# A change to a kernel

A Trainium2 kernel in Tile. Each change is traced through the code before it is run; then its result is given, and at the end why.

## The reference

~~~python
import jax, jax.numpy as jnp
from jax import lax
import numpy as np
D_MODEL = 1024
BATCH = 1
SEQ = 2048
DEPTH = 1
HEAD_DIM = 64
N_HEADS = D_MODEL // HEAD_DIM
N_SB_HEADS = N_HEADS // 2
N_CA_HEADS = N_HEADS - N_SB_HEADS
D_SB = N_SB_HEADS * HEAD_DIM
D_CA = N_CA_HEADS * HEAD_DIM
D_IN = 3 * D_SB + 3 * D_CA
D_FF = 4 * D_MODEL
CHUNK = 64
LEFT_CHUNKS = 8
BAND = (LEFT_CHUNKS + 1) * CHUNK
REL_CLIP = 128
N_REL = 2 * REL_CLIP + 1
Q_BLOCK = 128
EPS = 1e-6
NEG_INF = -1e30
kernel_name = "hybrid_stickbreak_chunkrel_adaln_encoder"
def rmsnorm(x, g):
    xf = x.astype(jnp.float32)
    y = xf * lax.rsqrt(jnp.mean(xf * xf, axis=-1, keepdims=True) + EPS)
    return (y * g.astype(jnp.float32)).astype(x.dtype)
def stick_breaking_attention(q, k, v):
    B, S, H, d = q.shape
    scale = d ** -0.5
    outs = []
    for start in range(0, S, Q_BLOCK):
        end = start + Q_BLOCK
        qb = q[:, start:end]
        kb = k[:, :end]
        vb = v[:, :end]
        z = jnp.einsum('bqhd,bkhd->bhqk', qb, kb).astype(jnp.float32) * scale
        t_idx = start + jnp.arange(Q_BLOCK)[:, None]
        s_idx = jnp.arange(end)[None, :]
        strict = s_idx < t_idx
        log_beta = jax.nn.log_sigmoid(z)
        log_1m_beta = jnp.where(strict, jax.nn.log_sigmoid(-z), 0.0)
        suffix = lax.cumsum(log_1m_beta, axis=3, reverse=True) - log_1m_beta
        w = jnp.where(strict, jnp.exp(log_beta + suffix), 0.0)
        outs.append(jnp.einsum('bhqk,bkhd->bqhd', w.astype(v.dtype), vb))
    return jnp.concatenate(outs, axis=1)
def chunked_relpos_attention(q, k, v, rel_bias):
    B, S, H, d = q.shape
    nc = S // CHUNK
    pad = LEFT_CHUNKS * CHUNK
    kp = jnp.pad(k, ((0, 0), (pad, 0), (0, 0), (0, 0))).reshape(B, nc + LEFT_CHUNKS, CHUNK, H, d)
    vp = jnp.pad(v, ((0, 0), (pad, 0), (0, 0), (0, 0))).reshape(B, nc + LEFT_CHUNKS, CHUNK, H, d)
    k_band = jnp.concatenate([kp[:, i:i + nc] for i in range(LEFT_CHUNKS + 1)], axis=2)
    v_band = jnp.concatenate([vp[:, i:i + nc] for i in range(LEFT_CHUNKS + 1)], axis=2)
    qc = q.reshape(B, nc, CHUNK, H, d)
    s = jnp.einsum('bnqhd,bnkhd->bnhqk', qc, k_band).astype(jnp.float32) * (d ** -0.5)
    qi = jnp.arange(CHUNK)[:, None]
    kj = jnp.arange(BAND)[None, :]
    rel = qi + pad - kj
    rel_idx = jnp.clip(rel, -REL_CLIP, REL_CLIP) + REL_CLIP
    bias = rel_bias[:, rel_idx].astype(jnp.float32)
    s = s + bias[None, None]
    key_pos = jnp.arange(nc)[:, None] * CHUNK + kj - pad
    valid = key_pos >= 0
    s = jnp.where(valid[None, :, None, None, :], s, NEG_INF)
    p = jax.nn.softmax(s, axis=-1)
    out = jnp.einsum('bnhqk,bnkhd->bnqhd', p.astype(v.dtype), v_band)
    return out.reshape(B, S, H, d)
def setup_inputs(seed: int = 0) -> dict:
    key = jax.random.key(seed)
    ks = jax.random.split(key, 16)
    f32 = jnp.float32
    x = jax.random.normal(ks[0], (BATCH, SEQ, D_MODEL), f32)
    c = jax.random.normal(ks[1], (BATCH, D_MODEL), f32)
    g_norm1 = 1.0 + 0.01 * jax.random.normal(ks[2], (DEPTH, D_MODEL), f32)
    w_in = jax.random.normal(ks[3], (DEPTH, D_MODEL, D_IN), f32) * D_MODEL ** -0.5
    g_q = 1.0 + 0.01 * jax.random.normal(ks[4], (DEPTH, HEAD_DIM), f32)
    g_k = 1.0 + 0.01 * jax.random.normal(ks[5], (DEPTH, HEAD_DIM), f32)
    rel_bias = 0.1 * jax.random.normal(ks[6], (DEPTH, N_CA_HEADS, N_REL), f32)
    w_o = jax.random.normal(ks[7], (DEPTH, D_MODEL, D_MODEL), f32) * D_MODEL ** -0.5
    g_norm2 = 1.0 + 0.01 * jax.random.normal(ks[8], (DEPTH, D_MODEL), f32)
    w1 = jax.random.normal(ks[9], (DEPTH, D_MODEL, D_FF), f32) * D_MODEL ** -0.5
    w2 = jax.random.normal(ks[10], (DEPTH, D_FF, D_MODEL), f32) * D_FF ** -0.5
    w_ada = jax.random.normal(ks[11], (DEPTH, D_MODEL, 6 * D_MODEL), f32) * (0.5 * D_MODEL ** -0.5)
    b_ada = 0.01 * jax.random.normal(ks[12], (DEPTH, 6 * D_MODEL), f32)
    return {"x": x, "c": c, "g_norm1": g_norm1, "w_in": w_in, "g_q": g_q, "g_k": g_k,
            "rel_bias": rel_bias, "w_o": w_o, "g_norm2": g_norm2, "w1": w1, "w2": w2,
            "w_ada": w_ada, "b_ada": b_ada}
def reference(x, c, g_norm1, w_in, g_q, g_k, rel_bias, w_o, g_norm2, w1, w2, w_ada, b_ada):
    B, S, D = x.shape
    split_pts = [D_SB, 2 * D_SB, 3 * D_SB, 3 * D_SB + D_CA, 3 * D_SB + 2 * D_CA]
    c_act = jax.nn.silu(c)
    for l in range(DEPTH):
        mod = c_act @ w_ada[l] + b_ada[l]
        sh1, sc1, gt1, sh2, sc2, gt2 = [m[:, None, :] for m in jnp.split(mod, 6, axis=-1)]
        h = rmsnorm(x, g_norm1[l]) * (1.0 + sc1) + sh1
        proj = h @ w_in[l]
        q_sb, k_sb, v_sb, q_ca, k_ca, v_ca = jnp.split(proj, split_pts, axis=-1)
        hs = lambda t, n: t.reshape(B, S, n, HEAD_DIM)
        o_sb = stick_breaking_attention(hs(q_sb, N_SB_HEADS), hs(k_sb, N_SB_HEADS), hs(v_sb, N_SB_HEADS))
        q_ca = rmsnorm(hs(q_ca, N_CA_HEADS), g_q[l])
        k_ca = rmsnorm(hs(k_ca, N_CA_HEADS), g_k[l])
        o_ca = chunked_relpos_attention(q_ca, k_ca, hs(v_ca, N_CA_HEADS), rel_bias[l])
        mixed = jnp.concatenate([o_sb.reshape(B, S, D_SB), o_ca.reshape(B, S, D_CA)], axis=-1)
        x = x + gt1 * (mixed @ w_o[l])
        h = rmsnorm(x, g_norm2[l]) * (1.0 + sc2) + sh2
        x = x + gt2 * (jnp.square(jax.nn.relu(h @ w1[l])) @ w2[l])
    return x
_drawn_inputs = setup_inputs
def setup_inputs(seed=0):
    import zlib
    import numpy as np
    out = dict(_drawn_inputs(seed))
    spreads = {}
    factors = {'g_norm1': 8.0, 'g_q': 8.0, 'g_k': 8.0, 'rel_bias': 8.0, 'g_norm2': 8.0, 'b_ada': 3.443}
    for name, (base, spread) in spreads.items():
        noise = np.random.default_rng([zlib.crc32(name.encode()), seed]).standard_normal(out[name].shape)
        drawn = base * np.exp(spread * noise) if base else spread * noise
        out[name] = __import__('jax').numpy.asarray(drawn.astype(out[name].dtype))
    for name, factor in factors.items():
        out[name] = (out[name] * factor).astype(out[name].dtype)
    return out
~~~

## The kernel

This version passes the check below. Parts that the changes do not touch are left out, as marked.

~~~python
from contextlib import ExitStack
from itertools import product
import concourse.bass as bass
import concourse.tile as tile
from concourse import mybir
from concourse.masks import make_identity
from concourse._compat import with_exitstack
F32 = mybir.dt.float32
F32R = mybir.dt.float32r
BF16 = mybir.dt.bfloat16
AF = mybir.ActivationFunctionType
ALU = mybir.AluOpType
AX = mybir.AxisListType
PSUM = bass.MemoryType.PSUM
DRAM = bass.MemoryType.DRAM
P = 128
S = 2048
# ... lines 18 to 21 left out
KT = D // P
TB = 512
NTB = S // TB
CW = 256
# ... lines 26 to 36 left out
    def add(self, ticks, job):
        self.jobs.append([ticks, job])
# ... lines 39 to 49 left out
def encoder_kernel(ctx, tc, xT, c, g1, g2, w_in, gqk, bias, w_o, w1, w2, w_ada, b_ada, out):
    nc = tc.nc
    act, dve, pool, sp = nc.scalar, nc.vector, nc.gpsimd, nc.sync
    pe = Ordered(tc, nc.tensor)
    osp = Ordered(tc, nc.sync)
    WIN = 640
    cpool = ctx.enter_context(tc.tile_pool(name="cpool", bufs=1))
    dram = ctx.enter_context(tc.tile_pool(name="dram", bufs=1, space=DRAM))
    rp = ctx.enter_context(tc.tile_pool(name="rp", bufs=2))
    rows = {}
    hx = ctx.enter_context(ExitStack())
    hxp = hx.enter_context(tc.tile_pool(name="hxp", bufs=KT))
# ... lines 62 to 67 left out
    scr_x = scratch("scr_x", [P, TB], NTB, KT)
# ... lines 69 to 72 left out
    ident = cpool.tile([P, P], F32, name="ident")
    make_identity(nc, ident)
    identb = cpool.tile([P, P], BF16, name="identb")
    dve.tensor_copy(identb, ident)
# ... lines 77 to 91 left out
    bcol = cpool.tile([P, 6 * KT], F32, name="bcol")
    mod = cpool.tile([P, 6 * KT], F32, name="mod")
    aff = cpool.tile([P, 2, KT], F32, name="aff")
    cols = cpool.tile([P, 184], F32, name="cols")
    pool.memset(cols, 0.0)
    small = {t: [cols[:, 8 * (4 * i + j) : 8 * (4 * i + j) + 1] for j in range(4)] for i, t in enumerate(("m0", "m1", "l", "r"))}
    def column(tag):
        small[tag].append(small[tag].pop(0))
        return small[tag][-1]
    later = Later()
# ... lines 102 to 116 stand in the diff
            x = src(k)
            if k == 0:
                act.activation(acc, x, AF.Square)
                continue
            sq = pl.tile([P, TB], F32, tag="nsq", name=f"nsq{tg}_{k}")
            act.activation(sq, x, AF.Square)
            (eng or dve).tensor_tensor(acc, acc, sq, op=ALU.add)
        return acc
    def norm_rstd(pl, pp, acc, tg, meanwhile=None):
        pv = pp.tile([P, TB], F32, tag="ps", name=f"pv{tg}")
        for i in range(4):
            pe.matmul(pv[:, i : i + 1], acc[:, i * P : (i + 1) * P], ones[:, 0:1], start=True, stop=True)
        v = pl.tile([P, 4], F32, tag="nv", name=f"nv{tg}")
# ... lines 130 to 149 stand in the diff
        hi, lo = dst[k][:, 0, :], dst[k][:, 1, :]
        act.activation(x, x, AF.Identity, scale=a, bias=b)
        split(hi, lo, x)
    def mm3(ps, st_hi, st_lo, mv_hi, mv_lo, first, last, more=False):
        pe.matmul(ps, st_hi, mv_hi, start=first, stop=False, skip_group_check=more)
        pe.matmul(ps, st_hi, mv_lo, start=False, stop=False, skip_group_check=more)
        pe.matmul(ps, st_lo, mv_hi, start=False, stop=last, skip_group_check=more)
    def store_qk(kind, ca, ps, pl, pair, tb, nm, g=None):
        st = pl.tile([P, 2, TB], F32R, tag="st", name=f"st{nm}")
        if g is None:
            split(st[:, 0, :], st[:, 1, :], ps)
        else:
            act.activation(st[:, 0, :], ps, AF.Copy, scale=g)
            dve.scalar_tensor_tensor(st[:, 1, :], ps, g, st[:, 0, :].bitcast(F32), op0=ALU.mult, op1=ALU.subtract)
        at = (ca, tb, pair)
        sp.dma_start(scr_k[at].rearrange("l d t -> d l t") if kind else scr_q[at], st.bitcast(F32))
    def store_v(ca, ps, pl, hf, tb, t2, nm):
        sv = pl.tile([P, 2, 4, 2, HD], F32R, tag="st", name=f"sv{nm}")
        split(sv[:, :, :, 0, :], sv[:, :, :, 1, :], ps.rearrange("p (t h d) -> p t h d", t=2, d=HD))
        sp.dma_start(
# ... lines 170 to 178 stand in the diff
        return xr
    SBQK, CAQK, VALS = (2, 3, 0, 1), (6, 7, 8, 9), (4, 5, 10, 11)
    with ExitStack() as ph:
        adap = ph.enter_context(tc.tile_pool(name="adap", bufs=1))
        adaw = ph.enter_context(tc.tile_pool(name="adaw", bufs=4))
        xp = ph.enter_context(tc.tile_pool(name="xp", bufs=KT + 2))
        np_ = ph.enter_context(tc.tile_pool(name="np_", bufs=2))
        padn = ph.enter_context(tc.tile_pool(name="padn", bufs=1))
        padn.tile([P, 32], F32, tag="pad", name="padn")
# ... lines 188 to 195 stand in the diff
        def ada_column(j, wa):
            m = mod[:, j : j + 1]
            dve.tensor_tensor_reduce(cb, wa, cs, 1.0, bcol[:, j : j + 1], ALU.mult, ALU.add, m)
        behind = Later()
        norms = Later()
        def ada(j, q=sp):
            wa = adaw.tile([P, D], F32, tag="wa", name=f"wa{j}")
            q.dma_start(wa, w_ada[j * P : (j + 1) * P, :])
            behind.add(2, lambda: ada_column(j, wa))
        def affine(which):
            sc = mod[:, (3 * which + 1) * KT : (3 * which + 2) * KT]
            dve.scalar_tensor_tensor(aff[:, which, :], sc, 1.0, gcol[:, which, :], op0=ALU.add, op1=ALU.mult)
        def load_raw(half, piece, q=sp):
            wr = wp.tile([P, KT, CW], F32, tag="wr", name=f"wr{half}_{piece}")
            q.dma_start(wr, w_in[piece])
            return wr
        def load_w(half, piece, q=sp, wr=None):
            if wr is None:
                wr = load_raw(half, piece, q)
# ... lines 215 to 221 stand in the diff
        def keep_w(half, piece, wh, wl):
            if half in (0, 2) and piece not in CAQK:
                for l, w in enumerate((wh, wl)):
                    sp.dma_start(scr_w[piece,][:, :, l, :], w.bitcast(F32))
        def project(piece, tb, ht, wh, wl):
            grp, hf = divmod(piece, 2)
            kind, ca = grp % 3, grp // 3
            nm = f"{piece}_{tb}"
            if not ca and kind < 2:
                for n in range(2):
                    ps = pp.tile([P, TB], F32, tag="ps", name=f"pq{nm}_{n}")
                    cl = slice(n * P, (n + 1) * P)
                    for k in range(KT):
                        mm3(ps, wh[:, k, cl], wl[:, k, cl], ht[k][:, 0, :], ht[k][:, 1, :], k == 0, k == KT - 1)
# ... lines 236 to 240 left out
            for t2 in range(2):
                ps = pp.tile([P, TB], F32, tag="ps", name=f"pt{nm}_{t2}")
                for tt in range(2):
                    tl = slice((2 * t2 + tt) * P, (2 * t2 + tt + 1) * P)
                    for k in range(KT):
                        mm3(
                            ps[:, tt * CW : (tt + 1) * CW], ht[k][:, 0, tl], ht[k][:, 1, tl],
                            wh[:, k, :], wl[:, k, :], k == 0, k == KT - 1,
# ... lines 249 to 253 left out
                sq = np_.tile([P, TB], F32, tag="nsq", name=f"csq{nm}_{t2}")
                act.activation(sq, ps, AF.Square)
                v = np_.tile([P, NH], F32, tag="cv", name=f"cv{nm}_{t2}")
                dve.tensor_reduce(v, sq.rearrange("p (h d) -> p h d", d=HD), axis=AX.X, op=ALU.add)
                dve.tensor_scalar(v, v, 1.0 / HD, EPS, op0=ALU.mult, op1=ALU.add)
                y = np_.tile([P, NH], F32, tag="cy", name=f"cy{nm}_{t2}")
                t = np_.tile([P, NH], F32, tag="ct", name=f"ct{nm}_{t2}")
                rsqrt(y, v, t)
                dve.tensor_tensor(
                    qh[:, 2 * t2 : 2 * t2 + 2, :].rearrange("p t (h d) -> p (t h) d", d=HD),
                    ps.rearrange("p (e d) -> p e d", d=HD),
                    y.unsqueeze(2).to_broadcast([P, NH, HD]),
                    op=ALU.mult,
                )
                if t2 == 1:
                    def turn(n):
                        pt = pp.tile([P, TB], F32, tag="ps", name=f"px{nm}_{n}")
                        for i in range(4):
                            pe.transpose(pt[:, i * P : (i + 1) * P], qh[:, i, n * P : (n + 1) * P], ident)
# ... lines 273 to 278 left out
        def prepare_wo(n):
            raw = stp.tile([P, KT, P], F32, tag="bg", name=f"wo{n}", bufs=2)
            sp.dma_start(raw, w_o[n])
            def rest():
                hi = stp.tile([P, KT, P], F32R, tag="st", name=f"woh{n}")
                lo = stp.tile([P, KT, P], F32R, tag="st", name=f"wol{n}")
                split(hi, lo, raw)
                for l, w in enumerate((hi, lo)):
                    sp.dma_start(scr_wo[n,][:, l, :, :], w.bitcast(F32))
            behind.add(2, rest)
        def prepare_bias(h):
            b = stp.tile([P, WIN], F32, tag="bg", name=f"b{h}", bufs=2)
            sp.dma_start(b, bias[h])
            def rest():
                pool.memset(b[0:HD, WIN - HD :], NEG)
                pool.memset(b[HD:P, 0:HD], NEG)
                sp.dma_start(scr_b[h,], b)
            behind.add(2, rest)
        xts, hts, ws = {}, {}, {}
        def load_x(tb, q=sp):
            xts[tb] = []
            for k in range(KT):
# ... lines 301 to 322 stand in the diff
            hts[tb] = ht
            for k in range(KT):
                norm_apply(0, xts[tb][k], k, ht, np_, f"a{tb}")
        whole = {}
        def h_tile(tb):
            if tb % 2:
                return [hxp.tile([P, 2, TB], F32R, tag="hx", name=f"ht{tb}_{k}") for k in range(KT)]
            whole[tb] = hp.tile([P, KT, 2, TB], F32R, tag="hp", name=f"ht{tb}")
            return [whole[tb][:, k] for k in range(KT)]
        act, dve, pool = (Ordered(tc, e) for e in (act, dve, pool))
# ... lines 333 to 339 left out
        def load_first(k):
            if k % 2 == 0:
                wraw.append(wp.tile([P, 2, 3, CW], F32, tag="wr", name=f"wf{k}"))
# ... lines 343 to 346 left out
        def first_scale(k):
            g = gcol[:, 0, k : k + 1]
            act.activation(aff[:, 0, k : k + 1], mod[:, KT + k : KT + k + 1], AF.Identity, scale=g, bias=g)
        for k in range(2):
            load_first(k)
        acc = norm_sums(np_, lambda k: xts[3][k], "a3")
        act.activation(cg, cb, AF.Sigmoid)
        for i in range(2):
            dve.tensor_tensor(*(t[:, i * TB : (i + 1) * TB] for t in (cs, cg, cb)), op=ALU.mult)
# ... lines 356 to 362 stand in the diff
        wl2 = wp.tile([P, KT, CW], F32R, tag="wl", name="wl0_2")
        ws[2] = (wh2, wl2)
        pss = [pp.tile([P, TB], F32, tag="ps", name=f"pq{p}_3_{n}") for p in first for n in range(2)]
        def first_w(k):
            wr = wraw[k // 2][:, k % 2]
            split(wide[:, k, 0, :, :], wide[:, k, 1, :, :], wr[:, 0:2, :], pool)
            split(wh2[:, k, :], wl2[:, k, :], wr[:, 2, :], pool)
        def first_x(k):
# ... lines 371 to 378 stand in the diff
                load_first(k + 2)
            if k + 1 < KT:
# ... lines 381 to 387 stand in the diff
                first_x(k + 4)
            for m, p in enumerate(first):
                hi, lo = (wh2[:, k], wl2[:, k]) if p == 2 else (wide[:, k, 0, p], wide[:, k, 1, p])
                for n in range(2):
                    cl = slice(n * P, (n + 1) * P)
                    mm3(
                        pss[2 * m + n], hi[:, cl], lo[:, cl], hts[3][k][:, 0, :], hts[3][k][:, 1, :],
                        k == 0, k == KT - 1,
                    )
# ... lines 397 to 422 left out
        for n, (f, p, t) in enumerate(jobs):
            at = keys.index((f, p))
            for key in keys[at : at + 3]:
                if key not in wts and key not in raws:
                    raws[key] = load_raw(*key)
            for key in keys[at : at + (1 if n == 1 else 2)]:
                if key not in wts:
                    wts[key] = load_w(*key, wr=raws[key])
            if (f, p, t) == (0, 3, 2):
                norms.flush()
# ... lines 433 to 436 left out
            if (f, p, t) == (0, 10, 2):
                norms.flush()
# ... lines 439 to 441 left out
            if (f, p, t) == (1, 6, 1):
                norms.flush()
                end_norm(0, h_tile(0))
                sp.dma_start(scr_h, whole[0].bitcast(F32))
            for _ in project(p, t, hts[t], *wts[f, p]):
                behind.tick()
                norms.tick()
# ... lines 449 to 459 left out
    with ExitStack() as ph:
        kp0 = ph.enter_context(tc.tile_pool(name="kp0", bufs=3))
        owp = ph.enter_context(tc.tile_pool(name="owp", bufs=3))
        hx2 = ph.enter_context(tc.tile_pool(name="hx2", bufs=KT // 2))
        xrp = ph.enter_context(tc.tile_pool(name="xrp", bufs=3))
        fp = ph.enter_context(tc.tile_pool(name="fp", bufs=3))
        kp1 = ph.enter_context(tc.tile_pool(name="kp1", bufs=3))
        op = ph.enter_context(tc.tile_pool(name="op", bufs=2))
        pado = ph.enter_context(tc.tile_pool(name="pado", bufs=1))
        pado.tile([P, 80], F32, tag="pad", name="pado")
        zw = ph.enter_context(tc.tile_pool(name="zw", bufs=12))
        wtp = ph.enter_context(tc.tile_pool(name="wtp", bufs=4))
        zp = ph.enter_context(tc.tile_pool(name="zp", bufs=6))
        ppz = ph.enter_context(tc.tile_pool(name="ppz", bufs=4, space=PSUM))
        ppo = ph.enter_context(tc.tile_pool(name="ppo", bufs=2, space=PSUM))
        ppd = ph.enter_context(tc.tile_pool(name="ppd", bufs=2, space=PSUM))
# ... lines 476 to 500 left out
        def finish(u):
# ... lines 502 to 507 left out
            act.copy(tmp[r : r + HD, :], u.acc[q : q + HD, :])
# ... lines 509 to 511 left out
        def keep(u, o):
            os = op.tile([P, 2, TB], F32R, tag="os", name=f"os{u.nm}", bufs=1)
            split(os[:, 0, :], os[:, 1, :], o, pool)
            sp.dma_start(scr_m[u.g, u.ca * 4 + u.h // 2], os.bitcast(F32))
# ... lines 516 to 518 left out
        class Unit:
# ... lines 520 to 524 left out
            def transposes(self, j):
# ... lines 526 to 528 left out
                for qi in range(q0, q1):
                    pe.transpose(wt[:, qi * P : (qi + 1) * P], self.weights(qi, kb), ident)
                self.wt[j] = wt
            def parts(self, j):
# ... lines 533 to 535 left out
                wh = wtp.tile([P, TB], F32R, tag="wth", name=f"wth{nm}")
                wl = wtp.tile([P, TB], F32R, tag="wtl", name=f"wtl{nm}")
                cols = slice(q0 * P, q1 * P)
                split(wh[:, cols], wl[:, cols], wt[:, cols])
                self.wt[j] = (wh, wl, cols, kb)
            def values(self, j):
# ... lines 542 to 544 left out
                wh, wl, cols, kb = self.wt.pop(j)
                end = self.last and j == len(self.blocks) - 1
                pe.matmul(self.acc[:, cols], self.v[:, kb, :], wh[:, cols], start=self.first and j == 0, stop=False)
                pe.matmul(self.acc[:, cols], self.v[:, kb, :], wl[:, cols], start=False, stop=end)
                if end:
                    soon.append(lambda: finish(self))
        class SB(Unit):
# ... lines 552 to 568 left out
            def scores(self, qi):
# ... lines 570 to 573 left out
                qs = slice(qi * P, (qi + 1) * P)
# ... lines 575 to 578 left out
            def soft1(self, qi):
# ... lines 580 to 585 left out
                act.activation(b[:, :n], z[:, :n], AF.Sigmoid, scale=0.125)
                act.activation(z[:, :n], z[:, :n], AF.Sigmoid, scale=-0.125)
                before = ones[:, 0:1] if self.diag else self.carry[qi]
                pool.tensor_copy(pt[:, 0:1], before)
                dve.tensor_tensor_scan(
                    pt[:, 1 : n + 1], z[:, :n], zero.to_broadcast([P, n]), 1.0 if self.diag else before,
                    op0=ALU.mult, op1=ALU.add,
                )
                pool.tensor_tensor(b[:, :n], b[:, :n], pt[:, :n], op=ALU.mult)
# ... lines 595 to 601 left out
        class CA(Unit):
            ca = 1
            def __init__(self, h, g):
                super().__init__(h, g, True, True)
                self.weight = 0.9 * (1 if g < NTB - 1 else 0.55)
                self.nk = min(2 * TB, S - g * TB)
                order = [3] + [kb for kb in (4, 2, 1, 0, 5, 6, 7) if kb < self.nk // P]
                self.blocks = [(kb, max(0, kb - 4), min(4, kb + 1)) for kb in order]
            def load(self):
# ... lines 611 to 614 left out
                sp.dma_start(self.bt, scr_b[h,])
# ... lines 616 to 620 left out
            def scores(self, qi):
                nm = f"{self.nm}_{qi}"
                n, hn = self.size(qi)
                if qi == 0 and n > hn:
                    self.tails = ppz.tile([P, TB], F32, tag="z", name=f"ct{nm}")
                    for i in range(STEPS):
                        t = self.tails[:, i * P : (i + 1) * P]
                        ks = slice(i * P + TB, i * P + WIN)
                        for l in range(2):
                            pe.matmul(t, self.q[:, l, i * P : (i + 1) * P], self.k[:, ks], start=l == 0, stop=l == 1)
                self.z = z = ppz.tile([P, TB], F32, tag="z", name=f"cz{nm}")
                ks = slice(qi * P, qi * P + hn)
                for l in range(2):
                    pe.matmul(z[:, :hn], self.q[:, l, qi * P : (qi + 1) * P], self.k[:, ks], start=l == 0, stop=l == 1)
# ... lines 635 to 657 left out
            def soft2(self, qi):
# ... lines 659 to 663 left out
                act.activation(e[:, :n], self.s[:, :n], AF.Exp, bias=self.m, scale=-1.0, accum_out=l)
                self.ws.append(e)
                def scale():
                    dve.reciprocal(r, l)
                    pool.tensor_tensor(e[:, :n], e[:, :n], r.to_broadcast([P, n]), op=ALU.mult)
                first.append(scale)
# ... lines 670 to 673 left out
        class Filler:
            def __init__(self, make, *x):
                self.tiles = []
                self.gen = make(self, *x)
                self.src = next(self.gen)
            def fetch(self, n):
                while len(self.tiles) < n:
                    pl = (hx2, hxp, hxp)[turn[0] % 3]
                    turn[0] += 1
                    for k in range(len(self.tiles), len(self.tiles) + KT // 2):
                        t = pl.tile([P, 2, TB], F32R, tag="hx", name=f"fx{turn[0]}_{k}")
                        sp.dma_start(t.bitcast(F32), self.src(k))
                        self.tiles.append(t)
            def ahead(self):
                if self.src:
                    self.fetch(KT // 2)
            def moving(self):
                if self.src:
                    self.fetch(KT)
                return self.tiles
        def fill_qkv(self, tb, ht, pieces):
            self.tiles = ht or []
            yield None if ht else lambda k: scr_h[:, k]
            ht = self.moving()
            def load(piece, i):
                w = owp.tile([P, KT // 2, 2, CW], F32R, tag="ow", name=f"fw{tb}_{piece}_{i}")
                sp.dma_start(w.bitcast(F32), scr_w[piece,][:, i * 4 : i * 4 + 4, :, :])
# ... lines 701 to 703 left out
            for n, piece in enumerate(pieces):
                grp, hf = divmod(piece, 2)
                w, nxt = nxt, []
                for j in range(2):
# ... lines 708 to 712 left out
                    for tt in range(last + 1):
                        tl = slice((2 * j + tt) * P, (2 * j + tt + 1) * P)
# ... lines 715 to 734 left out
        def outproj(self, g):
            yield lambda k: scr_m[g, k]
            def load(n):
                w = owp.tile([P, 2, KT, P], F32R, tag="ow", name=f"ow{g}_{n}")
                sp.dma_start(w.bitcast(F32), scr_wo[n,])
# ... lines 740 to 743 left out
            for n in range(KT):
                w, xr = nxt
# ... lines 746 to 756 left out
                yield lambda n=n, ps=ps, xr=xr: finish_row(g, n, ps, xr)
        def finish_row(g, n, ps, xr):
            residual(g, n, ps, xr)
            if g < 2:
                return
            def square():
                sq = rows[g] if n == 0 else op.tile([P, TB], F32, tag="otmp", name=f"sq{g}_{n}")
                act.activation(sq, xr, AF.Square)
                if n:
                    soon.append(lambda: add(sq))
            def add(sq):
                pool.tensor_tensor(rows[g], rows[g], sq, op=ALU.add)
                if n == KT - 1:
                    later.add(3, second)
            def second():
                dg = norm_rstd(op, ppd, rows[g], f"m{g}")
                later.add(5, lambda: third(dg))
            def third(dg):
                pr = ppd.tile([P, TB], F32, tag="ps", name=f"prm{g}")
                for i in range(4):
                    pe.matmul(pr[:, i * P : (i + 1) * P], ones, dg[:, i, :], start=True, stop=True)
                later.add(1, lambda: dve.tensor_copy(rows[g], pr))
# ... lines 779 to 782 left out
        STEPS = 4
# ... lines 784 to 790 left out
        filler = [Filler(fill_qkv, 1, hts[1], (2, 3, 0, 1, 10, 11)), Filler(fill_qkv, 0, None, (2, 3, 0, 1, 4, 5, 10, 11))]
# ... lines 792 to 796 left out
        def fill(part):
# ... lines 798 to 801 left out
            while credit >= 1 and filler and not rest:
                got = next(filler[0].gen, None)
                if got is None:
# ... lines 805 to 816 left out
        def force(f):
# ... lines 818 to 820 left out
            return got is not None
# ... lines 822 to 840 left out
        ldq = sp
        act, dve, pool = (Ordered(tc, e) for e in (act, dve, pool))
        steps = [(u, st) for u in units for st in range(STEPS)]
        units[0].scores(0)
        for i in range(len(steps) + LAG):
# ... lines 846 to 851 left out
            front, fs = steps[i] if i < len(steps) else (None, 0)
            back, bs = steps[i - LAG] if i >= LAG else (None, 0)
# ... lines 854 to 856 left out
            if back is not None:
# ... lines 858 to 861 left out
            if front is not None:
# ... lines 863 to 868 left out
            if front is not None:
# ... lines 870 to 872 left out
            while len(late) > AVLAG:
                value(*late.pop(0))
            if i + 1 < len(steps):
                u, st = steps[i + 1]
                u.scores(st)
            fill(front.weight if front else 0.6)
            later.tick()
        for u, j in late:
            value(u, j)
# ... lines 882 to 889 stand in the diff
    PRODUCTS = (1, 6, 5, 7, 2, 3, 4)
    scr_hid = scratch("scr_hid", [P, 2, TB], 2, 8, NP // 2)
    scr_s = scratch("scr_s", [P, 2, TB], 7, NP // 2)
    with ExitStack() as ph:
        hop = ph.enter_context(tc.tile_pool(name="hop", bufs=1))
        tp = ph.enter_context(tc.tile_pool(name="tp", bufs=7))
        np2 = ph.enter_context(tc.tile_pool(name="np2", bufs=2))
        accp = ph.enter_context(tc.tile_pool(name="accp", bufs=12))
        padm = ph.enter_context(tc.tile_pool(name="padm", bufs=1))
        padm.tile([P, 80], F32, tag="pad", name="padm")
        rawp = ph.enter_context(tc.tile_pool(name="rawp", bufs=8))
        opp = ph.enter_context(tc.tile_pool(name="opp", bufs=8))
        pp = ph.enter_context(tc.tile_pool(name="ppM", bufs=8, space=PSUM))
        def operand(src, nm, eng=None, dst=None):
            o = opp.tile([P, 2, TB], F32R, tag="op", name=f"op{nm}") if dst is None else dst
            split(o[:, 0, :], o[:, 1, :], src, eng)
            return o
# ... lines 907 to 913 left out
        def bank(nm):
            return pp.tile([P, TB], F32, tag="ps", name=f"ps{nm}")
        hops = {}
        def norm2(tb, wait):
            acc = rp.tile([P, TB], F32, tag="r", name=f"r{tb}")
            for k in range(KT):
                x = temp(f"xn{tb}_{k}")
                sp.dma_start(x, scr_x[tb, k])
# ... lines 922 to 924 left out
            def second():
                dg = norm_rstd(np2, pp, acc, f"m{tb}")
                def third():
                    pr = bank(f"r{tb}")
                    for i in range(4):
                        pe.matmul(pr[:, i * P : (i + 1) * P], ones, dg[:, i, :], start=True, stop=True)
                    dve.tensor_copy(acc, pr)
# ... lines 932 to 934 left out
        def right_blocks(mb, k):
            y = {}
            for nm, tb, kk in (("11", 2 * mb + 1, k), ("12", 2 * mb, k), ("21", 2 * mb + 1, k + HK), ("22", 2 * mb, k + HK)):
                t = y[nm] = temp(f"y{mb}_{k}_{nm}")
                sp.dma_start(t, scr_x[tb, kk])
                pool.tensor_tensor(t, t, rows[tb], op=ALU.mult)
                act.activation(t, t, AF.Identity, scale=aff[:, 1, kk : kk + 1], bias=mod[:, 3 * KT + kk : 3 * KT + kk + 1])
            def put(i, src):
                hops[i, k] = hop.tile([P, 2, TB], F32R, tag=f"h{i}_{k}", name=f"h{mb}_{i}_{k}")
                operand(src, "", dst=hops[i, k])
            put(1, y["11"])
            t1 = column_sum(dve, y["11"], y["12"], y["11"], ALU.subtract)
            put(5, t1)
            put(3, y["22"])
            t3 = column_sum(dve, y["12"], y["22"], y["12"], ALU.subtract)
            put(7, t3)
            t2 = column_sum(dve, y["22"], y["22"], t1, ALU.subtract)
            put(6, t2)
            put(2, y["21"])
            put(4, column_sum(dve, y["21"], y["21"], t2, ALU.subtract))
        class Step:
            tiles = frees = 1
            def prepare(self):
                pass
            def run(self):
                pass
        class First(Step):
# ... lines 962 to 971 stand in the diff
                    for s in range(2):
                        d[s] = rawp.tile([P, KT, P], F32, tag="raw", name=f"w1_{self.mb}_{j}_{s}")
                        sp.dma_start(d[s], w1[2 * j + s])
                    self.sums(d)
                return d
            def sums(self, d):
                for s in range(2):
                    d[f"{s + 1}1"] = d[s][:, 0:HK, :].rearrange("p k f -> p (k f)")
                    d[f"{s + 1}2"] = d[s][:, HK:KT, :].rearrange("p k f -> p (k f)")
                s1, s2, s3, s4 = (temp(f"s{self.nm}_{n}") for n in range(4))
                column_sum(pool, s1, d["21"], d["22"], ALU.add)
                column_sum(pool, s2, s1, d["11"], ALU.subtract)
                column_sum(pool, s3, d["11"], d["21"], ALU.subtract)
                column_sum(pool, s4, d["12"], s2, ALU.subtract)
                d["S", 5], d["S", 6], d["S", 7], d["S", 3] = s1, s2, s3, s4
            def run(self):
                d, i, nm = First.pair[self.mb, self.j], self.i, self.nm
                home = {2: 1, 4: 7}.get(i, i)
                if home == i:
                    d["ps", i] = bank(nm)
                ps = d["ps", home]
                for k in range(HK):
                    ks = slice(k * P, (k + 1) * P)
                    h = hops[i, k]
                    first, last = home == i and k == 0, k == HK - 1
                    mm3(ps, self.w[:, 0, ks], self.w[:, 1, ks], h[:, 0, :], h[:, 1, :], first, last, home != i)
                if i == 1:
                    d["u"] = kept(f"u{nm}")
                    act.copy(d["u"], ps)
# ... lines 1001 to 1011 left out
                if i == 3:
                    c12 = self.hidden(column_sum(dve, d["v"], ps, d["v"], ALU.add))
                    t1 = column_sum(dve, kept(f"a{nm}"), c12, d["c11"], ALU.subtract)
                    self.keep(5, t1)
                    d["t2"] = column_sum(dve, kept(f"b{nm}"), d["c22"], t1, ALU.subtract)
                    self.keep(6, d["t2"])
                    self.keep(7, column_sum(dve, c12, d["c22"], c12, ALU.subtract))
                if i == 4:
                    c21 = self.hidden(column_sum(dve, d["u"], ps, d["u"], ALU.add), 2)
                    self.keep(4, column_sum(dve, kept(f"e{nm}"), c21, d["t2"], ALU.subtract))
                    del First.pair[self.mb, self.j]
# ... lines 1023 to 1028 left out
            def keep(self, i, src):
                sp.dma_start(scr_hid[self.mb, i, self.j // 2][:, self.j % 2, :], src)
        def second_sums(j):
            r = [rawp.tile([P, 2, TB], F32, tag="raw", name=f"w2s_{j}_{s}") for s in range(2)]
            for s in range(2):
                sp.dma_start(r[s].rearrange("p r n -> p (r n)"), w2[2 * j + s])
            a11, a21, a12, a22 = r[0][:, 0, :], r[0][:, 1, :], r[1][:, 0, :], r[1][:, 1, :]
            def out(i, a, b, op):
                t = column_sum(dve, temp(f"z{j}_{i}"), a, b, op)
                sp.dma_start(scr_s[i - 1 if i < 7 else 0, j // 2][:, j % 2, :], t)
                return t
            s1 = out(5, a21, a22, ALU.add)
            s2 = out(6, s1, a11, ALU.subtract)
            out(7, a11, a21, ALU.subtract)
            out(3, a12, s2, ALU.subtract)
        class Second(Step):
            tiles = frees = 2
            banks, raws, whole = {}, {}, {}
            def __init__(self, mb, i, j):
                self.mb, self.i, self.j, self.nm = mb, i, j, f"{mb}_{i}_{j}"
            def prepare(self):
                mb, i, j = self.mb, self.i, self.j
                if j % 2 == 0:
                    h = rawp.tile([P, 2, TB], F32, tag="raw", name=f"hr{self.nm}")
                    sp.dma_start(h, scr_hid[mb, i, j // 2])
                    w = rawp.tile([P, 2, TB], F32, tag="raw", name=f"wr{self.nm}")
                    if i in (1, 2, 4):
                        r, s = {1: (0, 0), 2: (0, 1), 4: (1, 1)}[i]
                        for q in range(2):
                            sp.dma_start(w[:, q, :], w2[2 * (j + q) + s][:, r * TB : (r + 1) * TB])
                    else:
                        sp.dma_start(w, scr_s[i - 1 if i < 7 else 0, j // 2])
                    Second.raws[mb, i] = h, w
                h, w = Second.raws[mb, i]
                self.h = operand(h[:, j % 2, :], f"h{self.nm}")
                self.w = operand(w[:, j % 2, :], f"v{self.nm}")
            def run(self):
                mb, i, j = self.mb, self.i, self.j
# ... lines 1067 to 1070 left out
                for n in range(HK):
                    ns = slice(n * P, (n + 1) * P)
# ... lines 1073 to 1079 left out
            def base(self):
                i, d = self.i, Second.whole
                tb = 2 * self.mb + (i in (2, 4))
                for n in range(HK):
                    nn = n + HK * (i in (7, 4))
                    x = d["x", n] = temp(f"x{self.nm}_{n}")
                    sp.dma_start(x, scr_x[tb, nn])
                    u = d[{7: "v", 2: "s", 3: "v", 4: "u"}[i], n]
                    dve.scalar_tensor_tensor(x, u, mod[:, 5 * KT + nn : 5 * KT + nn + 1], x, op0=ALU.mult, op1=ALU.add)
            def out(self, n, ps):
                i, d = self.i, Second.whole
                tb = 2 * self.mb + (i in (2, 4))
                if i == 1:
                    d["s", n] = kept(f"s{self.nm}_{n}")
                    act.copy(d["s", n], ps)
# ... lines 1095 to 1105 left out
                dve.scalar_tensor_tensor(x, ps, mod[:, 5 * KT + nn : 5 * KT + nn + 1], x, op0=ALU.mult, op1=ALU.add)
                sp.dma_start(out[nn * P : (nn + 1) * P, tb * TB : (tb + 1) * TB], x)
        class Mixed(Step):
            parts = {}
            def __init__(self, g, n):
                self.g, self.n = g, n
                self.tiles = 0 if n else KT
                self.frees = KT if n == KT - 1 else 0
            def prepare(self):
                g, n = self.g, self.n
                if n == 0:
                    for k in range(KT):
                        m = Mixed.parts[k] = opp.tile([P, 2, TB], F32R, tag="op", name=f"opm{g}_{k}")
                        sp.dma_start(m.bitcast(F32), scr_m[g, k])
            def load(self):
                g, n = self.g, self.n
                w = [rawp.tile([P, KT, P], F32R, tag="raw", name=f"wo{g}_{n}_{l}") for l in range(2)]
                for l in range(2):
                    sp.dma_start(w[l].bitcast(F32), scr_wo[n,][:, l, :, :])
                self.w = w
            def load_row(self):
                g, n = self.g, self.n
                self.xr = kept(f"xr{g}_{n}")
                sp.dma_start(self.xr, xT[n * P : (n + 1) * P, g * TB : (g + 1) * TB])
            def run(self):
                g, n = self.g, self.n
                w = self.w
                ps = bank(f"o{g}_{n}")
                for k in range(KT):
                    m = Mixed.parts[k]
                    mm3(ps, w[0][:, k, :], w[1][:, k, :], m[:, 0, :], m[:, 1, :], k == 0, k == KT - 1)
                residual(g, n, ps, self.xr)
        steps, jobs = [], {}
        def at(n, job):
# ... lines 1140 to 1146 stand in the diff
                    at(len(steps) + 7 * j + 2, lambda j=j: second_sums(j))
            steps += [First(mb, j, i) for j in range(NP) for i in PRODUCTS]
            if mb:
                at(len(steps) + 20, lambda: norm2(1, 3))
                at(len(steps) + 40, lambda: norm2(0, 3))
                for k in range(HK):
                    at(len(steps) + 60 + 10 * k, lambda k=k: right_blocks(0, k))
            steps += [Second(mb, i, j) for i in PRODUCTS for j in range(NP)]
        ready = used = 0
        ahead = iter(steps)
        nxt = next(ahead)
        for n, s in enumerate(steps):
            while nxt is not None and ready - used + nxt.tiles <= 8:
                nxt.prepare()
                ready += nxt.tiles
                nxt = next(ahead, None)
            for m in range(KT // 2) if n == 0 else (n + 3,):
                if m < KT:
                    steps[m].load()
# ... lines 1166 to 1173 stand in the diff
            used += s.frees
            later.tick()
def _lay_out(i):
    import numpy as np
    rel = np.clip(np.arange(640)[None, :] - np.arange(P)[:, None], -128, 128) + 128
    col = lambda v: v.reshape(-1, P).T
    return {
        "xT": i["x"][0, ::-1].T,
        "c": i["c"][0],
        "g1": col(i["g_norm1"][0]),
# ... lines 1184 to 1193 left out
def kernel(**inputs):
# ... lines 1195 to 1203 left out
    out = nc.dram_tensor("out_0_dram", (D, S), F32, kind="ExternalOutput").ap()
# ... lines 1205 to 1209 left out
~~~

## The check

Each version is built for the chip and then run in the instruction-level simulator with its race detector on. The run must end, and the outputs must be finite and agree with the reference within bounds. A version can fail by a data race, a semaphore race, a deadlock, NaN or inf, wrong values, a read of memory that it has not written, or a refusal by the build. The simulator fills memory that was never written with NaN and refuses most reads of bytes that still belong to an earlier tile. Tile gives a tile its slot at its first write; tiles of one tag take their slots in the order in which the code first writes them, while other ready work may be reordered; a deadlock over slots is found when the kernel is built.

## Change 1, to the kernel above

~~~diff
--- before.py
+++ after.py
@@ -102,15 +102,13 @@
     def split(hi, lo, src, lo_eng=None):
         act.copy(hi, src)
         (lo_eng or dve).tensor_tensor(lo, src, hi.bitcast(F32), op=ALU.subtract)
-    def rsqrt(y, v, t, meanwhile=None):
+    def rsqrt(y, v, t):
         n = v.shape[-1]
         pool.tensor_tensor(y, v, mhalf[:, :n], op=ALU.pow)
-        if meanwhile:
-            meanwhile()
-        dve.tensor_tensor(t, y, y, op=ALU.mult)
-        dve.tensor_tensor(t, t, v, op=ALU.mult)
-        dve.tensor_scalar(t, t, -0.5, 1.5, op0=ALU.mult, op1=ALU.add)
-        dve.tensor_tensor(y, y, t, op=ALU.mult)
+        pool.tensor_tensor(t, y, y, op=ALU.mult)
+        pool.tensor_tensor(t, t, v, op=ALU.mult)
+        pool.tensor_scalar(t, t, -0.5, 1.5, op0=ALU.mult, op1=ALU.add)
+        pool.tensor_tensor(y, y, t, op=ALU.mult)
     def norm_sums(pl, src, tg, eng=None):
         acc = pl.tile([P, TB], F32, tag="nsa", name=f"nsa{tg}")
         for k in range(KT):
@@ -130,20 +128,19 @@
         dve.tensor_scalar(v, pv[:, 0:4], 1.0 / D, EPS, op0=ALU.mult, op1=ALU.add)
         y = pl.tile([P, 4], F32, tag="ny", name=f"ny{tg}")
         t = pl.tile([P, 4], F32, tag="nt", name=f"nt{tg}")
-        rsqrt(y, v, t, meanwhile)
+        rsqrt(y, v, t)
+        if meanwhile:
+            meanwhile()
         dg = pl.tile([P, 4, P], F32, tag="ndg", name=f"ndg{tg}", bufs=1)
-        for i in range(4):
-            dve.tensor_scalar_mul(dg[:, i, :], ident, y[:, i : i + 1])
+        dve.tensor_tensor(
+            dg, ident.unsqueeze(1).to_broadcast([P, 4, P]), y.unsqueeze(2).to_broadcast([P, 4, P]), op=ALU.mult
+        )
         return dg
-    def norm_spread(pl, pp, dg, tg, copy=True):
+    def norm_spread(pp, dg, tg):
         pr = pp.tile([P, TB], F32, tag="ps", name=f"pr{tg}")
         for i in range(4):
             pe.matmul(pr[:, i * P : (i + 1) * P], ones, dg[:, i, :], start=True, stop=True)
-        if not copy:
-            return pr
-        r = pl.tile([P, TB], F32, tag="nsa", name=f"nr{tg}")
-        dve.tensor_copy(r, pr)
-        return r
+        return pr
     def norm_apply(which, x, k, dst, pl, tg):
         j = 3 * which * KT + k
         a, b = aff[:, which, k : k + 1], mod[:, j : j + 1]
@@ -170,9 +167,10 @@
             scr_v[ca, tb, hf][t2 * 2 * P : (t2 + 1) * 2 * P].rearrange("(t p) h e -> p t (h e)", p=P),
             sv.rearrange("p t h l d -> p t (h l d)").bitcast(F32),
         )
+    stores = [sp]
     def residual(g, n, ps, xr):
         dve.scalar_tensor_tensor(xr, ps, mod[:, 2 * KT + n : 2 * KT + n + 1], xr, op0=ALU.mult, op1=ALU.add)
-        sp.dma_start(scr_x[g, n], xr)
+        stores[0].dma_start(scr_x[g, n], xr)
     def load_residual(g, n, pl):
         xr = pl.tile([P, TB], F32, tag="xr", name=f"xr{g}_{n}")
         sp.dma_start(xr, xT[n * P : (n + 1) * P, g * TB : (g + 1) * TB])
@@ -188,8 +186,8 @@
         stp = ph.enter_context(tc.tile_pool(name="stp", bufs=4))
         hp = ph.enter_context(tc.tile_pool(name="hp", bufs=1))
         wp = ph.enter_context(tc.tile_pool(name="wp", bufs=2))
+        ppc = ph.enter_context(tc.tile_pool(name="ppC", bufs=1, space=PSUM))
         pp = ph.enter_context(tc.tile_pool(name="ppA", bufs=6, space=PSUM))
-        ppc = ph.enter_context(tc.tile_pool(name="ppC", bufs=1, space=PSUM))
         cb = adap.tile([P, D], F32, name="cb")
         cg = adap.tile([P, D], F32, name="cg")
         cs = ppc.tile([P, D], F32, name="cs")
@@ -215,7 +213,9 @@
             wh = wp.tile([P, KT, CW], F32R, tag="wh", name=f"wh{half}_{piece}")
             wl = wp.tile([P, KT, CW], F32R, tag="wl", name=f"wl{half}_{piece}")
             for k in (slice(0, KT // 2), slice(KT // 2, KT)):
-                split(wh[:, k], wl[:, k], wr[:, k], pool)
+                act.copy(wh[:, k], wr[:, k])
+                for kk in (slice(k.start, k.start + 2), slice(k.start + 2, k.stop)):
+                    pool.tensor_tensor(wl[:, kk], wr[:, kk], wh[:, kk].bitcast(F32), op=ALU.subtract)
             if q is sp:
                 keep_w(half, piece, wh, wl)
             return wh, wl
@@ -301,22 +301,15 @@
                 xt = xp.tile([P, TB], F32, tag="xt", name=f"xt{tb}_{k}")
                 q.dma_start(xt, xT[k * P : (k + 1) * P, tb * TB : (tb + 1) * TB])
                 xts[tb].append(xt)
-        rts = {}
         def start_norm(tb, wait=3):
             tg = f"a{tb}"
             acc = norm_sums(np_, lambda k: xts[tb][k], tg)
             def second():
                 dg = norm_rstd(np_, pp, acc, tg)
                 def third():
-                    rts[tb] = norm_spread(np_, pp, dg, tg, tb != 2)
-                    def scale(ks):
-                        for k in ks:
-                            (dve if tb == 2 else pool).tensor_tensor(xts[tb][k], xts[tb][k], rts[tb], op=ALU.mult)
-                    if tb == 2:
-                        scale(range(KT))
-                    else:
-                        for i in range(4):
-                            norms.add(i, lambda ks=(2 * i, 2 * i + 1): scale(ks))
+                    r = norm_spread(pp, dg, tg)
+                    for x in xts[tb]:
+                        dve.tensor_tensor(x, x, r, op=ALU.mult)
                 norms.add(3 if wait > 3 else min(2, wait), third)
             norms.add(wait, second)
         def end_norm(tb, ht):
@@ -356,7 +349,10 @@
         dg = norm_rstd(np_, pp, acc, "a3", lambda: ada_column(KT, adas[KT]))
         ada_column(0, adas[0])
         first_scale(0)
-        r3 = norm_spread(np_, pp, dg, "a3")
+        p3 = norm_spread(pp, dg, "a3")
+        dve.tensor_tensor(xts[3][0], xts[3][0], p3, op=ALU.mult)
+        r3 = np_.tile([P, TB], F32, tag="nsa", name="r3")
+        dve.tensor_copy(r3, p3)
         hts[3] = h_tile(3)
         wide = hp.tile([P, KT, 2, 2, CW], F32R, tag="hp", name="wide")
         wh2 = wp.tile([P, KT, CW], F32R, tag="wh", name="wh0_2")
@@ -371,8 +367,9 @@
             x = xts[3][k]
             (dve if k < 2 else pool).tensor_tensor(x, x, r3, op=ALU.mult)
         first_w(0)
+        norm_apply(0, xts[3][0], 0, hts[3], np_, "a3")
         first_w(1)
-        for k in range(4):
+        for k in range(1, 4):
             first_x(k)
         for k in range(KT):
             if k + 2 < KT:
@@ -381,7 +378,8 @@
                 for j in (KT + k + 1, k + 1):
                     ada_column(j, adas[j])
                 first_scale(k + 1)
-            norm_apply(0, xts[3][k], k, hts[3], np_, "a3")
+            if k:
+                norm_apply(0, xts[3][k], k, hts[3], np_, "a3")
             if k + 2 < KT:
                 first_w(k + 2)
             if k + 4 < KT:
@@ -882,8 +880,10 @@
         while soon:
             soon.pop(0)()
         later.flush()
+        act, dve, pool = nc.scalar, nc.vector, nc.gpsimd
+        stores[0] = act
         drain()
-        act, dve, pool = nc.scalar, nc.vector, nc.gpsimd
+        stores[0] = sp
     hx.close()
     NP = DFF // P // 2
     HK = KT // 2
@@ -962,10 +962,14 @@
             pair = {}
             def __init__(self, mb, j, i):
                 self.mb, self.j, self.i, self.nm = mb, j, i, f"{mb}_{j}_{i}"
-            def prepare(self):
+                if mb and j == 0 and i in PRODUCTS[:3]:
+                    self.tiles = self.frees = 0
+            def prepare(self, home=None):
+                if (home is None) != (self.tiles > 0):
+                    return
                 d, j, i = self.fetch(), self.j, self.i
                 src = {1: d["11"], 2: d["12"], 4: d["22"]}.get(i)
-                self.w = operand(d["S", i] if src is None else src, f"w{self.nm}")
+                self.w = operand(d["S", i] if src is None else src, f"w{self.nm}", dst=home)
             def fetch(self):
                 d, j = First.pair.setdefault((self.mb, self.j), {}), self.j
                 if not d:
@@ -1140,7 +1144,7 @@
             jobs.setdefault(n, []).append(job)
         steps += [Mixed(0, n) for n in range(KT)]
         for k in range(HK):
-            at(k, lambda k=k: right_blocks(1, k))
+            at((0, 1, 3, 5)[k], lambda k=k: right_blocks(1, k))
         for mb in (1, 0):
             if mb:
                 for j in range(NP):
@@ -1166,8 +1170,11 @@
             for m in (0, 1) if n == 0 else (n + 1,):
                 if m < KT:
                     steps[m].load_row()
-            if n == KT - 2:
+            if n == KT - 3:
                 steps[KT].fetch()
+            if n in (KT - 2, KT - 1):
+                for m in range(*((0, 2) if n < KT - 1 else (2, 3))):
+                    steps[KT + m].prepare(rawp.tile([P, 2, TB], F32R, tag="raw", name=f"opr{m}"))
             for job in jobs.get(n, ()):
                 job()
             s.run()
~~~

### Trace

1. Hunks, in order.
 - `rsqrt`: the refinement moves from dve to pool and `meanwhile` is dropped.
 - `norm_rstd`: `meanwhile` moves after the rsqrt; `dg` is one broadcast multiply.
 - `norm_spread`: returns the PSUM tile (tag `ps`) with no copy to `nsa`.
 - `residual`: stores through `stores[0]`.
 - Pools: `ppC` is opened before `ppA`.
 - `load_w`: one act copy, then two pool subtractions per half.
 - `start_norm`: eight dve multiplies against PSUM; `rts` goes.
 - First block: `p3`, x0 scaled directly, `r3` in `nsa`, `norm_apply(0)` early.
 - Drain: engines are rebound before it, and its stores go to act.
 - `First`: three steps get operands in rawp (tag `raw`).
 - Main loop: `right_blocks(1,k)` at 0, 1, 3, 5; fetch at n=5; prepares at n=6 and 7.

2. Operands of `rsqrt`. y, v, t come from `pl` or `np_`, both SBUF pools, and `mhalf` was already read by pool. `v` is produced by dve from `pv`, but into an SBUF tile, so GpSimd touches no PSUM. The chain y, t, t, t, y carries true dependencies that Tile tracks. The arithmetic is unchanged.

3. `dg`: `ident` [128,128] becomes [128,1,128], then [128,4,128]; `y` [128,4] becomes [128,4,1], then [128,4,128]. Element (p,i,q) = ident[p,q]*y[p,i], as in the old loop. `meanwhile` runs `ada_column(KT)`, and its result `mod[:, KT]` is read in `first_scale(0)`, called afterwards.

4. `norm_spread` now has callers `third` and the a3 line, both in the new form. The later phases print their own `pr` matmuls. In `third`, each `dve.tensor_tensor(x, x, r)` has one PSUM input, within the one-PSUM-tensor limit that the Trainium skill's PSUM page gives for VectorE. Can `pr` be held too long? Its eight readers are all traced inside `third`, before any further `ps` tile. `end_norm` follows `norms.flush()` where printed. Whether flush empties nested additions is not printed, but `third` was already a nested addition.

5. PSUM pools: `cs` is 4 KiB = 2 banks, `ppA` 6 banks, total 8, unchanged. `pss` takes all six `ps` slots; `p3` must be free, and its two readers (x0 multiply, `r3` copy) precede the matmuls.

6. First block. For k=0, before the loop: x0 is multiplied by `p3`, `first_w(0)`, then `norm_apply(0)` reads `aff[:,0,0]` from `first_scale(0)` and `mod[:,0]` from `ada_column(0)`. Both are written before. `first_x` then covers 1, 2, 3 and the loop adds 4..7. `if k:` skips the second application for k=0 only. At k=1, `first_scale(1)` was called in trip 0. At k=7, x7 was scaled in trip 3. Is any x scaled twice? x0 once through `p3`, the rest once through `r3`. Ordered act: copy of w0, x0, copy of w1; none needs a later act item.

7. `load_w`: slice(0,4) gives (0,2),(2,4); slice(4,8) gives (4,6),(6,8). All eight k are written before `keep_w` reads them.

8. Drain. `act` is rebound to `nc.scalar`, so `stores[0].dma_start(scr_x[g,n], xr)` is issued from ACT, a legal plain HWDGE DMA. The next phase reads `scr_x` from sp. Two queues give no order by themselves, as the DMA page warns; only a completion wait does. `scr_x` comes from `scratch`, whose body is omitted; the same tiles were already written by one DMA and read by another under Tile's tracking. The xr slot likewise waits on the store. Dropping the `Ordered` wrapper removes queue edges, not data edges. The body of `drain` is left out.

9. `prepare` guard. Ordinary step, home None: True != True is False, so it proceeds. Special step, home None: True != False, returns. Special with home: False != False, proceeds. `KT+m` for m = 0, 1, 2 is i = 1, 6, 5, exactly `PRODUCTS[:3]`. Each is prepared once, and run at n = 8, 9, 10 after n = 6, 6, 7.

10. `opp` count: at n=0 ready=8 by Mixed; Mixed 1..7 and steps 8..10 add 0; step 11 needs 9, stops. After n=7 used=8. At n=8 steps 11..18 take eight slots, whose earlier holders have been read. Steps 8..10 free 0. Balanced.

11. `raw` count, 8 slots of 4 KiB. n=0 loads Mixed 0..3: 8. n=4 loads Mixed 7. At n=5 Mixed 5, 6, 7 hold 6, the fetch adds 2: 8. At n=6: Mixed 6, 7 hold 4, d 2, opr0/opr1 2: 8. At n=7: 2+2+2+1 = 7. At n=8 step 15 fetches two with d (already wholly read once step 14 is prepared) and three opr tiles: fits. n=10: opr2, pair 1 and two `w2s`: 5. Every slot needed is freed by code that stands earlier.

12. `temp` count; the helper is omitted, `tp` has bufs=7. At n=5 the fetch makes s1..s4, then the job `right_blocks(1,3)` makes y11, y12, y21, y22, all live together. If they share one tag this is 8 against 7. Deadlock? The load of y22 must wait for one of s1..s4. s2 (S6) is last read by `operand` into opr1, later in code at n=6. That needs a `raw` slot freed by Mixed 5's matmuls, and those need only loaded weights, `Mixed.parts` and a bank. None needs y22 or hops of k=3. act, dve, pool and sp are unwrapped here, so this ready work may pass the waiting load; pe is ordered, but Mixed 5 precedes every First. No other temp is first written between y22 and that read. So y22 gets s2's slot and no cycle forms. The same answer holds if the first three y loads wait on k=2's tiles, which are freed by earlier code.

13. Values at k=3: hops[i,3] are needed from step 8; the job at n=5 traces before them, so the dependency exists. Moved k=2 to n=3 is likewise early.

14. Weighing: no fault is certain. The riskiest new access is the y22 temp at n=5, oversubscribed by one, closed by `steps[KT + m].prepare(...)` at m=1, which releases S6 without needing y22. Next is the ACT store of `scr_x`, resting on tracked dependencies. The forecast is a pass; the remaining risk is a build-time slot deadlock.

Verdict before the run: it passes the check (chance of passing: 80 in 100).

### Result

The version passed the check. It also gave the right result on a Trainium2 chip.

## Why change 1 passed

A near version produced NaN or inf:

~~~text
NonfiniteError: scr_w2_212 has 262144 nan elements, 100%
~~~

From that version to this one:

~~~diff
--- before.py
+++ after.py
@@ -215,6 +215,6 @@
             for k in (slice(0, KT // 2), slice(KT // 2, KT)):
                 act.copy(wh[:, k], wr[:, k])
-                for q in (slice(k.start, k.start + 2), slice(k.start + 2, k.stop)):
-                    pool.tensor_tensor(wl[:, q], wr[:, q], wh[:, q].bitcast(F32), op=ALU.subtract)
+                for kk in (slice(k.start, k.start + 2), slice(k.start + 2, k.stop)):
+                    pool.tensor_tensor(wl[:, kk], wr[:, kk], wh[:, kk].bitcast(F32), op=ALU.subtract)
             if q is sp:
                 keep_w(half, piece, wh, wl)
~~~

The change replaces one `split` per half in `load_w` with an act copy and an inner loop, and the next statement is `if q is sp:`, which tests the parameter `q=sp`. The inner loop's variable is `kk`, so `q` still names the queue and `keep_w(half, piece, wh, wl)` runs.

The near version named that variable `q`. After the loop `q` was a slice, `q is sp` was false on every call, and `keep_w` was never reached from there. `wh` and `wl` were correct in SBUF, so only their DRAM copies `scr_w` were missing. `fill_qkv` later loads `scr_w[piece,][:, i * 4 : i * 4 + 4, :, :]`, which is 128 × 4 × 2 × 256 = 262144 elements, the count in the message, all NaN. The name `scr_w2_212` likely means piece 2, the first piece in both filler lists.

The deciding rule is Python's scoping, seen in the code: a `for` target inside a function rebinds a parameter of the same name. The NaN fill of unwritten memory is the stated behaviour of the simulator. The earlier kernel's loop used `k`, so `q` survived there too. The near version on a chip: not run.

The trace in hindsight. Step 7 reached the right place and recounted the slices, but took the call for granted: "All eight k are written before `keep_w` reads them". It never tested that `if q is sp` still sees the queue, which `kk` preserves. The PSUM reads (4), the first block (6), the operand guard (9) and the slot counts (10, 11) hold on recount. The pass settles the doubts of steps 8 and 12, namely the act-issued `scr_x` stores and y22 as an eighth temp against `bufs=7`; both rested partly on left-out bodies (`scratch`, `drain`, `temp`), as did step 4 on the flush.

To carry over. When an edit adds a loop inside a builder function, check that its variable does not reuse a parameter name that a later test reads, here `q` before `if q is sp`, since a store skipped that way appears only as unwritten DRAM at a later load.
